# A change to a kernel

A Trainium2 kernel in raw Bass for eight cores. Each change is traced through the code before it is run; then its result is given, and at the end why.

## The inputs

From the reference program:

~~~python
D_MODEL = 1024
BATCH = 8
SEQ = 4096
DEPTH = 1
HEAD_DIM = 64
HEADS_PER_GROUP = 4
DILATION_PATTERNS = ((128, 1), (512, 4), (2048, 16))
N_ATTN_GROUPS = len(DILATION_PATTERNS)
N_ATTN_HEADS = N_ATTN_GROUPS * HEADS_PER_GROUP
ATTN_WIDTH = N_ATTN_HEADS * HEAD_DIM
ATTN_OUT_WIDTH = HEADS_PER_GROUP * HEAD_DIM
N_BUCKETS = 32
MAX_DISTANCE = 2048
SSM_WIDTH = D_MODEL // 2
SSM_GROUP = 16
SSM_GROUPS = SSM_WIDTH // SSM_GROUP
SSM_STATE = 64
DT_MIN = 1e-3
DT_MAX = 1e-1
D_FF = 4 * D_MODEL
ALPHA = (2.0 * DEPTH) ** 0.25
BETA = (8.0 * DEPTH) ** -0.25
LN_EPS = 1e-5
NEG_INF = -1e30
IN_WIDTH = 3 * ATTN_WIDTH + SSM_WIDTH + 2 * D_MODEL
SPLITS = (ATTN_WIDTH, 2 * ATTN_WIDTH, 3 * ATTN_WIDTH, 3 * ATTN_WIDTH + SSM_WIDTH)
kernel_name = "hybrid_s5_dilated_attn_gated_deepnorm"
def setup_inputs(seed: int = 0) -> dict:
    key = jax.random.key(seed)
    ks = jax.random.split(key, 24)
    nrm = jax.random.normal
    sd = D_MODEL ** -0.5
    x = nrm(ks[0], (BATCH, SEQ, D_MODEL), jnp.float32)
    w_in = jnp.concatenate([
        nrm(ks[1], (DEPTH, D_MODEL, 2 * ATTN_WIDTH)) * sd,
        nrm(ks[2], (DEPTH, D_MODEL, ATTN_WIDTH)) * (BETA * sd),
        nrm(ks[3], (DEPTH, D_MODEL, SSM_WIDTH)) * sd,
        nrm(ks[4], (DEPTH, D_MODEL, 2 * D_MODEL)) * sd,
    ], axis=-1)
    b_gate = 0.02 * nrm(ks[5], (DEPTH, 2 * D_MODEL))
    lambda_re = -0.5 + 0.01 * nrm(ks[6], (DEPTH, SSM_GROUPS, SSM_STATE))
    lambda_im = jnp.broadcast_to(math.pi * jnp.arange(SSM_STATE, dtype=jnp.float32),
                                 (DEPTH, SSM_GROUPS, SSM_STATE)) + 0.0
    log_dt = jax.random.uniform(ks[7], (DEPTH, SSM_GROUPS), jnp.float32,
                                math.log(DT_MIN), math.log(DT_MAX))
    bs = (2.0 * SSM_GROUP) ** -0.5
    ssm_b_re = nrm(ks[8], (DEPTH, SSM_GROUPS, SSM_STATE, SSM_GROUP)) * bs
    ssm_b_im = nrm(ks[9], (DEPTH, SSM_GROUPS, SSM_STATE, SSM_GROUP)) * bs
    ssm_c_re = nrm(ks[10], (DEPTH, SSM_GROUPS, SSM_GROUP, SSM_STATE)) * 0.5
    ssm_c_im = nrm(ks[11], (DEPTH, SSM_GROUPS, SSM_GROUP, SSM_STATE)) * 0.5
    ssm_d = nrm(ks[12], (DEPTH, SSM_GROUPS, SSM_GROUP))
    w_glu = nrm(ks[13], (DEPTH, SSM_WIDTH, 2 * SSM_WIDTH)) * SSM_WIDTH ** -0.5
    w_ssm_proj = nrm(ks[14], (DEPTH, SSM_WIDTH, D_MODEL)) * SSM_WIDTH ** -0.5
    rel_bias = 0.1 * nrm(ks[15], (N_BUCKETS, N_ATTN_HEADS))
    w_attn_proj = nrm(ks[16], (DEPTH, ATTN_OUT_WIDTH, D_MODEL)) * ATTN_OUT_WIDTH ** -0.5
    w_out = nrm(ks[17], (DEPTH, D_MODEL, D_MODEL)) * (BETA * sd)
    ln1_g = 1.0 + 0.02 * nrm(ks[18], (DEPTH, D_MODEL))
    ln1_b = 0.02 * nrm(ks[19], (DEPTH, D_MODEL))
    w_up = nrm(ks[20], (DEPTH, D_MODEL, D_FF)) * (BETA * sd)
    w_down = nrm(ks[21], (DEPTH, D_FF, D_MODEL)) * (BETA * D_FF ** -0.5)
    ln2_g = 1.0 + 0.02 * nrm(ks[22], (DEPTH, D_MODEL))
    ln2_b = 0.02 * nrm(ks[23], (DEPTH, D_MODEL))
    return {"x": x, "w_in": w_in, "b_gate": b_gate, "lambda_re": lambda_re,
            "lambda_im": lambda_im, "log_dt": log_dt, "ssm_b_re": ssm_b_re,
            "ssm_b_im": ssm_b_im, "ssm_c_re": ssm_c_re, "ssm_c_im": ssm_c_im,
            "ssm_d": ssm_d, "w_glu": w_glu, "w_ssm_proj": w_ssm_proj,
            "rel_bias": rel_bias, "w_attn_proj": w_attn_proj, "w_out": w_out,
            "ln1_g": ln1_g, "ln1_b": ln1_b, "w_up": w_up, "w_down": w_down,
            "ln2_g": ln2_g, "ln2_b": ln2_b}
~~~

## The kernel

This version passes the check below. Parts that the changes do not touch are left out, as marked.

~~~python
import math
from contextlib import ExitStack
import numpy as np
import concourse.bass as bass
import concourse.mybir as mybir
from concourse.bass_utils import run_bass_kernel_spmd
F32 = mybir.dt.float32
BF16 = mybir.dt.bfloat16
AF = mybir.ActivationFunctionType
ALU = mybir.AluOpType
D = 1024
L = 4096
NCORES = 8
DFF = 4096
INW = 4864
# ... lines 16 to 21 left out
KB = 1024
# ... lines 23 to 29 left out
    return np.where(dist < max_exact, dist, large)
def _layout(items):
    cols, off = {}, 0
    for name, n in items:
# ... lines 34 to 43 stand in the diff
def build_smalls_p(b_gate, lambda_re, lambda_im, log_dt):
    a = np.zeros((128, SP_N), np.float32)
    _put(a, SP_COLS, "ident", np.eye(128, dtype=np.float32))
    _put(a, SP_COLS, "iota", np.broadcast_to(np.arange(512, dtype=np.float32)[None, :], (128, 512)))
    _put(a, SP_COLS, "kvals", np.broadcast_to(
        np.array([1, 2, 3, 4, 5, 6, 7, 8, 7, 6, 5, 4, 3, 2, 1, 0], np.float32)[None, :], (128, 16)))
    _put(a, SP_COLS, "sgn", np.concatenate([np.ones(64), -np.ones(64)])[:, None])
    s_idx = np.arange(128) % 8
    _put(a, SP_COLS, "maskM", (s_idx[None, :] >= s_idx[:, None]).astype(np.float32))
    _put(a, SP_COLS, "bgate", b_gate.reshape(16, 128).T)
    lr, li = lambda_re.T, lambda_im.T
    _put(a, SP_COLS, "lamre", np.concatenate([lr, lr], 0))
# ... lines 56 to 67 stand in the diff
    _put(a, SB_COLS, "b2raw", np.concatenate([bim, bre], 0))
    cre, cim = c_re.transpose(2, 0, 1), c_im.transpose(2, 0, 1)
    _put(a, SB_COLS, "c1raw", np.concatenate([cre, cim], 0))
    _put(a, SB_COLS, "c2", np.concatenate([cim, cre], 0))
    return a
# ... lines 73 to 85 left out
KB = 1024
def build_program():
# ... lines 88 to 91 left out
    def sem(name):
        return es.enter_context(nc.semaphore(name))
    def sems(name, n):
        return [sem(f"{name}{i}") for i in range(n)]
    def sb(name, off, shape, dt=F32):
        n = int(np.prod(shape))
        h = nc.alloc_sbuf_tensor_at(name, [128, n], dt, offset=BASE + off)
        v = h[:, :]
        if len(shape) > 1:
            names = " ".join(f"a{i}" for i in range(len(shape)))
            v = v.rearrange(f"p ({names}) -> p {names}", **{f"a{i}": int(s) for i, s in enumerate(shape)})
        return v
    x_d = dram_in("x", [L, D])
    w_in_d = dram_in("w_in", [D, INW])
    smP_d = dram_in("smalls_p", [128, SP_N])
    smB_d = dram_in("smalls_b", [128, SB_N])
# ... lines 108 to 116 left out
    xT_d = dram_in("xT", [D, L])
    ud_d = nc.dram_tensor("u_scratch", [512, 4096], BF16, kind="Internal").ap()
# ... lines 119 to 126 left out
    def kcp(ap):
        return ap.rearrange("(kc p) j -> p kc j", p=128)
    ps = es.enter_context(nc.psum_tensor("ps", [128, 4096], F32))
    bank = [ps[:, b * 512:(b + 1) * 512] for b in range(8)]
    smP = sb("smP", 0, [SP_N])
    o0 = (SP_N * 4 + 63) // 64 * 64
    identb = sb("identb", o0, [128], BF16)
    rp = sb("rp", o0 + 768, [32])
    f8p = sb("f8p", o0 + 896, [32])
    e_dt = sb("e_dt", o0 + 1024, [32])
    e_a = sb("e_a", o0 + 1152, [32])
    e_b = sb("e_b", o0 + 1280, [32])
    def sp_(name):
        o, n = SP_COLS[name]
        return smP[:, o:o + n]
    ident_f = sp_("ident")
    st6 = sb("st6", o0 + 1408, [4, 12])
    mv = sb("mv", o0 + 1600, [4, 2])
    rstd = sb("rstd", o0 + 1632, [4])
    xT = sb("xT", 6 * KB, [8, L], BF16)
    d_smP = sem("d_smP")
    s_prA, s_prV = sem("prep_act"), sem("prep_dve")
    SEQ = (2, 3, 4, 5, 0, 1)
    NU, NA = 176, 48
    def unit(n):
        if n < NA:
            b, i = n // 6, n % 6
            return ("u", b, i) if i < 4 else ("q", 0, b) if i == 4 else ("k", 0, b)
        k8, i = (n - NA) // 8, (n - NA) % 8
        if i in (0, 2, 4):
            return ("v", 3 * k8 + i // 2, 0)
        x = 5 * k8 + (0, 0, 0, 1, 0, 2, 3, 4)[i]
        return ("q" if x % 16 < 8 else "k", 1 + x // 16, x % 8)
    def evicted(n):
        q = unit(n)[0] == "q"
        return s_ed if q else s_ea, sum((unit(i)[0] == "q") == q for i in range(n + 1))
    def last_unit(kind, seq):
        return max(n for n in range(NU) if unit(n)[0] == kind and unit(n)[1] == seq)
    SLOTS = 18
    def slot_units(i):
        return [NA + j for j in range(128 * i // SLOTS, 128 * (i + 1) // SLOTS)]
    wu = sb("wu", 90 * KB, [8, 512], BF16)
    wqk = [sb(f"wqk{i}", 195 * KB + i * 4 * KB, [8, 256], BF16) for i in range(2)]
    wv = [sb(f"wv{i}", (203, 96)[i] * KB, [8, 256], BF16) for i in range(2)]
# ... lines 171 to 177 stand in the diff
    def dil_of(rho):
# ... lines 179 to 184 stand in the diff
            c = j * 768 + g * 256 + hp * 128
            e.dma_start(out=wqk[seq % 2][:, :, j * 128:(j + 1) * 128], in_=kcp(w_in_d[:, c:c + 128])).then_inc(d_wqk[seq % 2], 16)
    def load_wv(e, gi):
        c = 1536 + ORDER[gi] * 256
        e.dma_start(out=wv[gi % 2], in_=kcp(w_in_d[:, c:c + 256])).then_inc(d_wv[gi % 2], 16)
    def project(e, n):
        kind, a, blk = unit(n)
        bk = bank[n % 4]
        if n >= 4:
            e.wait_ge(*evicted(n - 4))
        if kind == "u":
            if blk == 0:
                e.wait_ge(d_xT[a], 16)
            for kc in range(8):
                m = e.matmul(bk, wu[:, kc, blk * 128:(blk + 1) * 128], xT[:, kc, a * 512:(a + 1) * 512], start=kc == 0, stop=kc == 7)
        elif kind == "v":
            d = DIL[ORDER[a // 16]]
            nblk = 32 // d
            xTd = xT.rearrange("p k (i a d) -> p k d i a", a=128, d=d)
            if a % 16 == 0:
                e.wait_ge(d_wv[a // 16 % 2], 16 * (a // 32 + 1))
            for j in range(2):
                t = 2 * (a % 16) + j
                for kc in range(8):
                    m = e.matmul(bk[:, j * 256:(j + 1) * 256], xTd[:, kc, t // nblk, t % nblk, :], wv[a // 16 % 2][:, kc, :],
                                 start=kc == 0, stop=kc == 7)
        else:
            w = "qk".index(kind)
            if w == 0 and blk == 0:
                e.wait_ge(d_wqk[a % 2], 32 * (a // 2 + 1))
            for kc in range(8):
                m = e.matmul(bk, wqk[a % 2][:, kc, w * 128:(w + 1) * 128], xT[:, kc, blk * 512:(blk + 1) * 512],
                             start=kc == 0, stop=kc == 7)
        m.then_inc(s_un, 1)
    def evict_u(e, n):
        b, m_ = unit(n)[1:]
        e.wait_ge(s_un, n + 1)
        c0 = b % 4 * 64
        e.copy(UTs[b // 4][m_][:, :, c0:c0 + 64], bank[n % 4].rearrange("p (c s) -> p s c", s=8)).then_inc(s_ea, 1)
    def qk_views(n):
        kind, seq, nt = unit(n)
        w = "qk".index(kind)
        d = dil_of(SEQ[seq])
        dst = qk[seq % 2][w].rearrange("p (r j) -> p r j", r=d)[:, :, nt * 512 // d:(nt + 1) * 512 // d]
        return dst, bank[n % 4].rearrange("p (j r) -> p r j", r=d)
    def evict_q(e, n):
        _, seq, nt = unit(n)
        if nt == 0 and seq >= 2:
            e.wait_ge(d_qst[0][seq % 2], 16 * (seq // 2))
        if nt == 0 and seq == 1:
            e.wait_ge(d_ust, 128)
        dst, src = qk_views(n)
        e.wait_ge(s_un, n + 1)
        e.tensor_scalar(dst, src, 0.125, None, ALU.mult).then_inc(s_ed, 1)
    def evict_k(e, n):
        _, seq, nt = unit(n)
# ... lines 241 to 244 left out
        dst, src = qk_views(n)
        e.wait_ge(s_un, n + 1)
        e.copy(dst, src).then_inc(s_ea, 1)
    def evict_v(e, n):
        y = unit(n)[1]
# ... lines 250 to 254 left out
        e.wait_ge(s_un, n + 1)
        src = bank[n % 4].rearrange("p (t q b c) -> p t q b c", t=2, q=2, b=2)
        for hp in range(2):
            dst = VSt[w % 2][:, hp, y % 2 * 2:y % 2 * 2 + 2, :].rearrange("p t (b c) -> p t b c", b=3)[:, :, 0:3:2, :]
            m = e.copy(dst, src[:, :, hp])
        m.then_inc(s_ea, 1)
        if y % 2:
            e.wait_ge(*evicted(n))
            t0 = (w % 8) * 4
            e.dma_start(out=v_d[w // 8].rearrange("q p t c -> p q t c")[:, :, t0:t0 + 4, :], in_=VSt[w % 2]).then_inc(d_vst[w % 2], 16)
    MT, L1b, L2b, WS1T, WS2T = [[sb(f"{nm}{i}", (134, 70)[i] * KB + k * 4 * KB, [16, 128], BF16) for i in range(2)]
# ... lines 266 to 281 stand in the diff
        o, n = SB_COLS[name]
        return smB[:, o:o + n]
    g16 = "p (g h) -> p g h"
# ... lines 285 to 294 stand in the diff
    fl = "p g h s -> p g (h s)"
    def outer_in(tab, k0, vec, g0):
        return (tab[:, g0:g0 + GB, None, k0:k0 + 8].to_broadcast([128, GB, 16, 8]),
                vec[:, g0:g0 + GB, :, None].to_broadcast([128, GB, 16, 8]))
    def of_groups(m, g0):
# ... lines 300 to 327 stand in the diff
        for k in range(5 * gb, 5 * gb + 5):
            tab, k0, vec = OUT[k % 5][3:]
            if k >= 2:
                e.wait_ge(s_cb, k - 1)
            a, b = outer_in(tab, k0, vec, gb * GB)
            e.tensor_tensor(outB[k % 2], a, b, ALU.mult).then_inc(s_ob, 1)
# ... lines 334 to 341 stand in the diff
        e.activation(magp, argm, AF.Exp).then_inc(s_sa, 1)
        e.activation(magn, argm, AF.Exp, scale=-1.0).then_inc(s_sa, 1)
        e.wait_ge(s_sv, 12)
        e.activation(s16, msf, AF.Sin, scale=-TWO_PI).then_inc(s_sa, 1)
# ... lines 346 to 352 stand in the diff
        def chained(ins):
            nonlocal n
            ins.then_inc(s_sv, 1)
            n += 1
            e.wait_ge(s_sv, n)
        def bc(v):
            return v[:, :, None].to_broadcast([128, 32, 16])
        e.wait_ge(d_smP, 16)
        e.tensor_copy(identb, ident_f).then_inc(s_prV, 1)
        e.wait_ge(s_prA, 1)
        e.tensor_tensor(e_a, sp_("lamre"), e_dt, ALU.mult).then_inc(s_prV, 1)
        e.wait_ge(s_prA, 2)
        e.tensor_tensor(e_a, sp_("lamim"), e_dt, ALU.mult).then_inc(s_prV, 1)
        e.wait_ge(s_prV, 3)
        e.tensor_scalar(e_a, e_a, 8.0, 1.0 / (2.0 * math.pi), ALU.mult, ALU.mult).then_inc(s_prV, 1)
        e.wait_ge(s_prV, 4)
        e.tensor_scalar(e_b, e_a, MAGIC, -MAGIC, ALU.add, ALU.add).then_inc(s_prV, 1)
        e.wait_ge(s_prV, 5)
# ... lines 371 to 377 stand in the diff
        chained(e.tensor_tensor(t32a, lamre, lamre, ALU.mult))
        chained(e.tensor_tensor(t32b, lamim, lamim, ALU.mult))
        chained(e.tensor_tensor(den, t32a, t32b, ALU.add))
        chained(e.reciprocal(den, den))
        chained(e.tensor_tensor(argm, bc(lrdt), kvb, ALU.mult))
        chained(e.tensor_tensor(turns, bc(th), kvb, ALU.mult))
        chained(e.tensor_scalar(turns, turns, 1.0 / (2.0 * math.pi), None, ALU.mult))
        e.wait_ge(s_sa, 3)
        chained(e.tensor_scalar(argm, turns, MAGIC, -MAGIC, ALU.add, ALU.add))
        chained(e.tensor_tensor(fr, turns, argm, ALU.subtract))
        chained(e.scalar_tensor_tensor(msf, fr, 0.5, fr, ALU.is_gt, ALU.subtract))
        chained(e.tensor_scalar(turns, fr, 0.25, None, ALU.add))
        e.wait_ge(s_sa, 4)
        chained(e.scalar_tensor_tensor(msf, turns, 0.5, turns, ALU.is_gt, ALU.subtract))
        e.wait_ge(s_sa, 5)
        chained(e.tensor_tensor(Pc, magp, c16, ALU.mult))
        chained(e.tensor_tensor(Ps, magp, s16, ALU.mult))
        chained(e.tensor_tensor(Nc, magn, c16, ALU.mult))
        chained(e.tensor_tensor(Ns, magn, s16, ALU.mult))
        abre, abim = Pc[:, :, 0], Ps[:, :, 0]
        chained(e.tensor_scalar(t32a, abre, -1.0, None, ALU.add))
        chained(e.tensor_tensor(t32b, t32a, lamre, ALU.mult))
        chained(e.tensor_tensor(kre, abim, lamim, ALU.mult))
        chained(e.tensor_tensor(kre, kre, t32b, ALU.add))
        chained(e.tensor_tensor(kre, kre, den, ALU.mult))
        chained(e.tensor_tensor(t32b, t32a, lamim, ALU.mult))
# ... lines 404 to 409 stand in the diff
        chained(e.tensor_tensor(tx, bc(kim), b2, ALU.mult))
        chained(e.tensor_tensor(Xb, Xb, tx, ALU.subtract))
        chained(e.tensor_tensor(Yb, bc(kre), b2, ALU.mult))
# ... lines 413 to 419 stand in the diff
            a, b = outer_in(tab, k0, vec, g0)
            if k >= 2:
                e.wait_ge(s_cb, k - 1)
            e.tensor_tensor(outA[k % 2], a, b, ALU.mult).then_inc(s_oa, 1)
# ... lines 424 to 457 stand in the diff
    t1s, t2s = sb("t1s", R4 + 22 * KB, [512]), sb("t2s", R4 + 24 * KB, [512])
    wss = [sb(f"wss{i}", R4 + (26 + 2 * i) * KB, [512]) for i in range(2)]
    V1s = [sb(f"V1s{i}", R4 + 30 * KB + i * 1088, [520], BF16) for i in range(2)]
    V2s = [sb(f"V2s{i}", R4 + 30 * KB + 2176 + i * 1088, [520], BF16) for i in range(2)]
    Ug = [sb(f"Ug{i}", R4 + 35 * KB + i * KB, [512], BF16) for i in range(4)]
    yG = [sb(f"yG{i}", R4 + 39 * KB + i * KB, [512], BF16) for i in range(2)]
    iota = sp_("iota")
    d_ug, d_yg = sems("d_ug", 4), sems("d_yg", 2)
    s_tv, s_ta, s_tp = sem("tab_dve"), sem("tab_act"), sem("tab_pool")
    s_pz, s_sd, s_sp, s_py, s_ga, s_vz = (sem("chunk_in"), sem("scan_dve"), sem("scan_pool"), sem("chunk_out"),
                                          sem("gelu"), sem("v_zeroed"))
# ... lines 469 to 479 stand in the diff
        if g >= 2:
            e.wait_ge(s_ta, 3 * (g - 2) + 2)
        e.wait_ge(s_tv, 3 * g + 1)
        e.tensor_scalar(f, tA, MAGIC, -MAGIC, ALU.add, ALU.add).then_inc(s_tv, 1)
        e.wait_ge(s_tv, 3 * g + 2)
        e.tensor_tensor(f, tA, f, ALU.subtract).then_inc(s_tv, 1)
    def tab_act(e, g):
# ... lines 487 to 490 left out
        e.activation(cs[:, 1, :], f, AF.Sin, scale=TWO_PI).then_inc(s_ta, 1)
        e.activation(cs[:, 0, :], f, AF.Sin, scale=TWO_PI / 2.0).then_inc(s_ta, 1)
        e.wait_ge(s_ta, 3 * g + 2)
        e.activation(cs[:, 0, :], cs[:, 0, :], AF.Square).then_inc(s_ta, 1)
    def tab_pool(e, g):
        e.wait_ge(s_ta, 3 * g + 3)
        e.tensor_scalar(tcs[g % 4][:, 0, :], tcs[g % 4][:, 0, :], -2.0, 1.0, ALU.mult, ALU.add).then_inc(s_tp, 1)
    def chunk_in(e, g):
        e.wait_ge(d_ug[g % 4], 16 * (g // 4 + 1))
# ... lines 500 to 506 stand in the diff
    def scan_dve(e, g):
        cs, ws = tcs[g % 4], wss[g % 2]
        e.wait_ge(s_pz, g + 1)
# ... lines 510 to 512 left out
        e.tensor_tensor(t1s, bank[4], cs[:, 0, :], ALU.mult).then_inc(s_sd, 1)
        e.tensor_tensor(t2s, bank[5], cs[:, 1, :], ALU.mult).then_inc(s_sd, 1)
        e.wait_ge(s_sd, 4 * g + 2)
        e.tensor_tensor(t1s, t1s, t2s, ALU.add).then_inc(s_sd, 1)
# ... lines 517 to 519 left out
        e.tensor_tensor_scan(ws, rp[:, g:g + 1].to_broadcast([128, 512]), t1s, 0.0, ALU.mult, ALU.add).then_inc(s_sd, 1)
# ... lines 521 to 528 left out
    def chunk_out(e, g):
        bk, gg = bank[6 + g % 2], g % 16
# ... lines 531 to 534 left out
        e.matmul(bk, MT[g // 16][:, gg, :], Ug[g % 4], start=True, stop=False)
        e.wait_ge(s_sp, 2 * (g + 1))
        e.matmul(bk, L1b[g // 16][:, gg, :], V1s[g % 2][:, 7:519], start=False, stop=False)
        e.matmul(bk, L2b[g // 16][:, gg, :], V2s[g % 2][:, 7:519], start=False, stop=True).then_inc(s_py, 1)
    def gelu(e, g):
        e.wait_ge(s_py, g + 1)
        if g >= 2:
            e.wait_ge(d_yg[g % 2], 16 * (g // 2))
        e.activation(yG[g % 2], bank[6 + g % 2], AF.Gelu_apprx_tanh).then_inc(s_ga, 1)
    def store_y(e, g):
# ... lines 545 to 556 stand in the diff
            for h in range(2):
                if 0 <= a < 32:
# ... lines 559 to 566 stand in the diff
                    project(e, n)
    def evict_act(e, n):
        kind = unit(n)[0]
        if kind == "u":
            evict_u(e, n)
        elif kind == "k":
            evict_k(e, n)
        elif kind == "v":
            evict_v(e, n)
    def act_first(e):
        act_poles(e)
# ... lines 578 to 599 stand in the diff
                store_y(e, c)
                store_y(e, c + 1)
            for n in js[6:]:
                evict_act(e, n)
    def dve_first(e):
# ... lines 605 to 610 stand in the diff
            a = 2 * (i - 1)
            if 0 <= a < 32:
                scan_dve(e, a)
# ... lines 614 to 633 stand in the diff
        load_wqk(e, 1)
        load_wv(e, 0)
        for gb in range(NGB):
# ... lines 637 to 648 stand in the diff
                scan_pool(e, a)
            if i < 16:
                tab_pool(e, 2 * i)
            if 0 <= a < 32:
# ... lines 653 to 655 left out
            for seq in range(3, 6):
                if last_unit("k", seq - 2) in slot_units(i):
                    e.wait_ge(s_un, last_unit("k", seq - 2) + 1)
                    load_wqk(e, seq)
            if last_unit("k", 4) in slot_units(i):
                e.wait_ge(s_un, last_unit("k", 4) + 1)
                load_bias(e, 0)
                load_bias(e, 1)
            if last_v(0) in slot_units(i):
                e.wait_ge(s_un, last_v(0) + 1)
                load_wv(e, 2)
    def last_v(gi):
        return last_unit("v", 16 * gi + 15)
    def sp_first(e):
        def store_u(half):
            e.wait_ge(*evicted(6 * (4 * half + 3) + 3))
            for m in range(4):
                dst = ud_d[m * 128:(m + 1) * 128].rearrange("p (s c) -> p s c", s=8)[:, :, half * 256:(half + 1) * 256]
                e.dma_start(out=dst, in_=UTs[half][m]).then_inc(d_ust, 16)
        def load_ug(g):
            if g >= 4:
                e.wait_ge(s_py, g - 3)
            e.dma_start(out=Ug[g % 4], in_=ud_d[g * 16:(g + 1) * 16].rearrange("h (s c) -> (h s) c", s=8)).then_inc(d_ug[g % 4], 16)
# ... lines 679 to 686 stand in the diff
        store_qk(0, 1)
        e.wait_ge(d_ust, 128)
        e.wait_ge(s_tv, 1)
# ... lines 690 to 708 left out
    d_bias, d_qkr, d_vr, d_YT = sems("d_bias", 2), sems("d_qkr", 2), sems("d_vr", 2), sem("d_YT")
    d_den, d_dcp, d_rec, d_Rb, d_y = sem("d_den"), sems("d_dcp", 2), sem("d_rec"), sems("d_Rb", 2), sems("d_y", 2)
    s_sc, s_ex, s_pv, s_acc = sem("scores"), sem("exp"), sem("pv"), sem("acc_dve")
    s_rcp, s_nrm = sem("den_recip"), sem("att_normed")
    def load_bias(e, rho):
        e.dma_start(out=bb[rho % 2], in_=biasT_d[rho]).then_inc(d_bias[rho % 2], 16)
    def score_part(e, rho, s):
# ... lines 716 to 729 left out
        S = bank[G % 2 * 2:G % 2 * 2 + 2]
        qT, kT = qk[rho % 2]
        for h in range(2):
            e.matmul(S[h], identb, bb[rho % 2][:, h, None, :].to_broadcast([128, 2, 256]), start=True, stop=False)
        for j in range(2):
            t = 2 * s + j
            nq = 128 if t % nblk == nblk - 1 else 256
            for h in range(2):
                hs = slice(h * 64, (h + 1) * 64)
# ... lines 739 to 741 left out
    def pv_part(e, rho, s):
# ... lines 743 to 749 left out
        bk = bank[4 + G % 2].rearrange("p (h j a) -> p h j a", h=2, j=2)
# ... lines 751 to 767 left out
    def act_att(e):
        for G in range(96):
# ... lines 770 to 772 left out
            e.activation(PT[G % 3].rearrange("p h c -> p (h c)"), ps[:, G % 2 * 1024:G % 2 * 1024 + 1024], AF.Exp).then_inc(s_ex, 1)
    def acc_part(e, rho, s):
# ... lines 775 to 779 left out
        src = bank[4 + G % 2].rearrange("p (h j a) -> p h j a", h=2, j=2)
# ... lines 781 to 785 left out
        else:
            e.tensor_tensor(accd, accd, src, ALU.add).then_inc(s_acc, 1)
# ... lines 788 to 792 left out
    def norm_piece(e, n):
        a = acc[n // 4]
        ps_ = slice(n % 4 * 1024, (n % 4 + 1) * 1024)
# ... lines 796 to 809 left out
    def pool_att(e):
# ... lines 811 to 813 left out
        e.dma_start(out=wg, in_=kcp(w_glu_d)).then_inc(d_wg, 16)
        e.dma_start(out=wsp, in_=kcp(wsp_d)).then_inc(d_wsp, 16)
# ... lines 816 to 820 left out
        e.dma_start(out=wap, in_=kcp(wap_d)).then_inc(d_wap, 16)
# ... lines 822 to 829 left out
    def den_out(e, n):
        ps_ = slice(n % 4 * 1024, (n % 4 + 1) * 1024)
# ... lines 832 to 839 left out
    def rec_out(e, n):
# ... lines 841 to 845 left out
        for h in range(2):
            e.dma_start(out=Rb[n % 2][h * 64:(h + 1) * 64, :], in_=rec_d[n, h:h + 1, :].to_broadcast([64, 1024])).then_inc(d_Rb[n % 2], 16)
# ... lines 848 to 852 left out
    def sp_att(e):
# ... lines 854 to 874 left out
        for n in range(8):
# ... lines 876 to 882 left out
            if n == 3:
# ... lines 884 to 886 left out
                e.dma_start(out=YT, in_=kcp(yd_d)).then_inc(d_YT, 16)
# ... lines 888 to 910 left out
    bgate = sp_("bgate")
    d_wg, d_wsp, d_wap, d_wgt, d_wout = sem("d_wg"), sem("d_wsp"), sem("d_wap"), sems("d_wgt", 4), sems("d_wout", 2)
    d_xTb, d_yb, d_x, d_hs, d_hb = sems("d_xTb", 2), sems("d_yb", 2), sems("d_x", 4), sems("d_hs", 4), sems("d_hb", 2)
    d_lnr = sem("d_lnr")
    s_pg, s_ag, s_gl = sem("glu_matmul"), sem("glu_sigmoid"), sem("glu_done")
    s_pm, s_am, s_dm = sem("merge_matmul"), sem("merge_sigmoid"), sem("merge_dve")
    s_po, s_do = sem("out_matmul"), sem("out_added")
    s_st, s_sq, s_rc = sem("ln_stats"), sem("ln_sqrt"), sem("ln_recip")
    s_ap, s_hc = sem("ln_applied"), sem("h_cast")
# ... lines 920 to 923 left out
    d_wup, d_wdn, d_hT, d_h, d_out = sems("d_wup", 8), sems("d_wdn", 8), sems("d_hT", 2), sems("d_h", 4), sems("d_out", 4)
    sq = [sb(f"sq{i}", i * 2 * KB, [512]) for i in range(2)]
    s_as = sem("up_square")
    s_pu, s_du, s_pd, s_dd = sem("up_matmul"), sem("up_squared"), sem("down_matmul"), sem("down_added")
    NB = 8
    def gate_piece(e, q):
        for k, c in enumerate((2816 + q * 256, 3840 + q * 256)):
            e.dma_start(out=wgt[q][:, :, k, :], in_=kcp(w_in_d[:, c:c + 256])).then_inc(d_wgt[q], 16)
    def load_xT(e, b):
        e.dma_start(out=xTb[b % 2], in_=kcp(xT_d)[:, :, b * 512:(b + 1) * 512]).then_inc(d_xTb[b % 2], 16)
# ... lines 934 to 936 left out
    def load_up(e, p):
        e.dma_start(out=wup[p], in_=kcp(wup_d[:, p * 512:(p + 1) * 512])).then_inc(d_wup[p], 16)
    def load_down(e, p):
        oh, kq = p // 4, p % 4
        e.dma_start(out=wdn[p], in_=kcp(wdn_d[kq * 1024:(kq + 1) * 1024, oh * 512:(oh + 1) * 512])).then_inc(d_wdn[p], 16)
    def pool_mix(e):
        e.wait_ge(s_sc, 96)
        gate_piece(e, 2)
        e.dma_start(out=wout[0], in_=kcp(wout_d[:, 0:512])).then_inc(d_wout[0], 16)
        e.wait_ge(s_nrm, 16)
        e.dma_start(out=wout[1], in_=kcp(wout_d[:, 512:1024])).then_inc(d_wout[1], 16)
# ... lines 948 to 982 left out
    def pe_mix(e):
# ... lines 984 to 1000 left out
        for b in range(NB):
# ... lines 1002 to 1034 left out
            for o in range(8):
# ... lines 1036 to 1040 left out
                for kc in range(8):
                    m = e.matmul(bank[o], mrg[:, kc, t * 128:(t + 1) * 128], wout[oh][:, kc, :], start=kc == 0, stop=kc == 7)
                m.then_inc(s_po, 1)
    def cast(e, n):
# ... lines 1045 to 1047 left out
        e.copy(hbf[n % 2], xh[n % 4]).then_inc(s_hc, 1)
# ... lines 1049 to 1053 left out
    def act_mix(e):
        def glu(b):
            for q in range(4 * b, 4 * b + 4):
# ... lines 1057 to 1059 left out
                e.activation(sgs[q % 2], bank[(q % 4) * 2 + 1], AF.Sigmoid).then_inc(s_ag, 1)
        glu(0)
        for b in range(NB):
            for m_ in range(8):
                Q = b * 8 + m_
                bk = bank[(Q % 2) * 4:(Q % 2) * 4 + 4]
# ... lines 1066 to 1068 left out
                e.activation(gsb[Q % 2], bk[0], AF.Sigmoid, bias=bgate[:, m_:m_ + 1]).then_inc(s_am, 1)
                e.wait_ge(s_pm, 4 * Q + 2)
                e.activation(gab[Q % 2], bk[1], AF.Sigmoid, bias=bgate[:, 8 + m_:9 + m_]).then_inc(s_am, 1)
# ... lines 1072 to 1088 left out
    def apply(e, n):
# ... lines 1090 to 1102 left out
        e.scalar_tensor_tensor(xb, xb, mv[:, t, 0:1], lnr[0], ALU.subtract, ALU.mult).then_inc(s_ap, 1)
        e.wait_ge(s_rc, NB + n - 31 if n >= 32 else n // 4 + 1)
        e.wait_ge(s_ap, 2 * n + 1)
        e.scalar_tensor_tensor(xb, xb, rstd[:, t:t + 1], lnr[1], ALU.mult, ALU.add).then_inc(s_ap, 1)
    def dve_mix(e):
        def glu(b):
            for q in range(4 * b, 4 * b + 4):
# ... lines 1110 to 1112 left out
                e.tensor_tensor(Y2b[:, m_, :].rearrange("p (c t) -> p t c", t=8), bank[m_ * 2].rearrange("p (t c) -> p t c", t=8),
                                sgs[q % 2].rearrange("p (t c) -> p t c", t=8), ALU.mult).then_inc(s_gl, 1)
        glu(0)
        for b in range(NB):
            for m_ in range(8):
                Q = b * 8 + m_
                bk = bank[(Q % 2) * 4:(Q % 2) * 4 + 4]
# ... lines 1120 to 1129 left out
                e.tensor_tensor(mrg[:, m_, :], gs, ga, ALU.add).then_inc(s_dm, 1)
# ... lines 1131 to 1140 left out
            for o in range(8):
# ... lines 1142 to 1146 left out
                e.scalar_tensor_tensor(xo, xo, ALPHA, bank[o], ALU.mult, ALU.add).then_inc(s_do, 1)
# ... lines 1148 to 1183 left out
    def pe_mlp(e):
        e.wait_ge(s_do, 64)
        for b in range(NB):
            e.wait_ge(d_hT[b % 2], 16 * (b // 2 + 1))
            for k in range(32):
# ... lines 1189 to 1195 left out
                for kc in range(8):
                    m = e.matmul(bank[k % 8], wup[k // 4][:, kc, (k % 4) * 128:(k % 4 + 1) * 128], hT[b % 2][:, kc, :],
                                 start=kc == 0, stop=kc == 7)
                m.then_inc(s_pu, 1)
            for i, (t, oh) in enumerate(down_order(b)):
                e.wait_ge(s_du, 32 * b + 25 + i)
                for kc in range(32):
                    if b == 0 and t == 0 and kc % 8 == 0:
                        e.wait_ge(d_wdn[oh * 4 + kc // 8], 16)
                    if i == 0 and kc in (24, 28):
                        e.wait_ge(s_du, 32 * b + kc + 4)
                    m = e.matmul(bank[i], a1[:, kc, t * 128:(t + 1) * 128], wdn[oh * 4 + kc // 8][:, kc % 8, :],
                                 start=kc == 0, stop=kc == 31)
                m.then_inc(s_pd, 1)
    def dve_mlp(e):
        for b in range(NB):
            for k in range(32):
# ... lines 1213 to 1216 left out
                e.scalar_tensor_tensor(a1[:, k, :], bank[k % 8], 0.0, sq[k % 2], ALU.is_gt, ALU.mult).then_inc(s_du, 1)
                if k % 8 == 3:
                    apply(e, 28 + 4 * b + k // 8)
            for i, (t, oh) in enumerate(down_order(b)):
# ... lines 1221 to 1224 left out
                e.scalar_tensor_tensor(xo, xo, ALPHA, bank[i], ALU.mult, ALU.add).then_inc(s_dd, 1)
# ... lines 1226 to 1229 left out
    def act_mlp(e):
        e.wait_ge(s_am, 128)
        for b in range(NB):
            for k in range(32):
# ... lines 1234 to 1237 left out
                e.activation(sq[k % 2], bank[k % 8], AF.Square).then_inc(s_as, 1)
# ... lines 1239 to 1275 left out
            sp_mix(e)
            sp_mlp(e)
    es.close()
    return nc
# ... lines 1280 to 1287 stand in the diff
    shared = {
        "w_in": np.ascontiguousarray(g("w_in")[0]), "smalls_p": smP, "smalls_b": smB,
        "w_glu": np.ascontiguousarray(g("w_glu")[0]), "bias_t": biasT,
        "w_ssm_proj": np.ascontiguousarray(g("w_ssm_proj")[0]),
# ... lines 1292 to 1296 left out
    return [dict(shared, x=np.ascontiguousarray(x[b]), xT=np.ascontiguousarray(x[b].T)) for b in range(x.shape[0])]
# ... lines 1298 to 1305 left out
~~~

## The check

Each version is built for the chip and then run in the instruction-level simulator with its race detector on. The run must end, and the outputs must be finite and agree with the reference within bounds. A version can fail by a data race, a semaphore race, a deadlock, NaN or inf, wrong values, a read of memory that it has not written, or a refusal by the build. The simulator fills memory that was never written with NaN and refuses most reads of bytes that still belong to an earlier tile. The race detector takes semaphore waits and drains, with what follows from them, as order. Queue order serves between TensorE's matmuls and transposes, except in the row-tile case below; on another engine it does not order a compute instruction's write after an earlier compute instruction's read, whatever the distance. It also counts as data races, when nothing orders them, two engines on one PSUM bank and 32-partition quadrant, reads included; two matmuls from different row tiles of one tiling mode into one bank and quadrant; and two Pool instructions in which different Q7 cores both read or both write the same 16 partitions, the cores being counted from each operand's start partition. A wait on an engine's compute instruction covers its earlier compute instructions. Most reads of SBUF or PSUM bytes last written under another tensor's name are refused, padding included.

## Change 1, to the kernel above

~~~diff
--- before.py
+++ after.py
@@ -34,10 +34,10 @@
         cols[name] = (off, n)
         off += n
     return cols, off
-SP_COLS, SP_N = _layout((("ident", 128), ("iota", 512), ("kvals", 16), ("sgn", 1), ("maskM", 128),
-                         ("bgate", 16), ("lamre", 32), ("lamim", 32), ("logdt", 32)))
-SB_COLS, SB_N = _layout((("lamre", 32), ("lamim", 32), ("logdt", 32), ("drep", 32),
-                         ("b1", 512), ("b2raw", 512), ("c1raw", 512), ("c2", 512)))
+SP_COLS, SP_N = _layout((("ident", 128), ("kvals", 16), ("sgn", 1), ("lamre", 32), ("lamim", 32), ("logdt", 32),
+                         ("bgate", 16), ("iota", 512), ("maskM", 128)))
+SP_EARLY = SP_COLS["iota"][0]
+SB_COLS, SB_N = _layout((("drep", 32), ("b1", 512), ("b2raw", 512), ("c1raw", 512), ("c2", 512)))
 def _put(a, cols, name, v):
     o, n = cols[name]
     a[:, o:o + n] = np.asarray(v, np.float32).reshape(128, n)
@@ -56,12 +56,8 @@
     _put(a, SP_COLS, "lamim", np.concatenate([li, li], 0))
     _put(a, SP_COLS, "logdt", np.broadcast_to(log_dt[None, :], (128, 32)))
     return a
-def build_smalls_b(lambda_re, lambda_im, log_dt, b_re, b_im, c_re, c_im, d_skip):
+def build_smalls_b(b_re, b_im, c_re, c_im, d_skip):
     a = np.zeros((128, SB_N), np.float32)
-    lr, li = lambda_re.T, lambda_im.T
-    _put(a, SB_COLS, "lamre", np.concatenate([lr, lr], 0))
-    _put(a, SB_COLS, "lamim", np.concatenate([li, li], 0))
-    _put(a, SB_COLS, "logdt", np.broadcast_to(log_dt[None, :], (128, 32)))
     _put(a, SB_COLS, "drep", np.repeat(d_skip.T, 8, axis=0))
     bre, bim = b_re.transpose(1, 0, 2), b_im.transpose(1, 0, 2)
     _put(a, SB_COLS, "b1", np.concatenate([bre, bim], 0))
@@ -171,7 +167,7 @@
     UTs = [[sb(f"UTs{half}{m}", (70, 118)[half] * KB + m * 4 * KB, [8, 256], BF16) for m in range(4)] for half in range(2)]
     VSt = [sb(f"VSt{i}", 90 * KB + i * 3 * KB, [2, 4, 192], BF16) for i in range(2)]
     qk = [[sb(f"{'qk'[w]}T{i}", 102 * KB + i * 16 * KB + w * 8 * KB, [L], BF16) for w in range(2)] for i in range(2)]
-    d_wu, d_xT, d_wqk, d_wv = sem("d_wu"), sems("d_xT", 8), sems("d_wqk", 2), sems("d_wv", 2)
+    d_wu, d_xT, d_wqk, d_wv = sems("d_wu", 2), sems("d_xT", 8), sems("d_wqk", 2), sems("d_wv", 2)
     d_ust, d_vst = sem("d_ust"), sems("d_vst", 2)
     d_qst = [sems("d_qst", 2), sems("d_kst", 2)]
     s_un, s_ea, s_ed, s_one = sem("unit_matmul"), sem("unit_copied_act"), sem("unit_copied_dve"), sem("v_ones")
@@ -179,6 +175,18 @@
         return DIL[ORDER[rho % 3]]
     def load_x(e, b):
         e.dma_start(out=xT[:, :, b * 512:(b + 1) * 512], in_=kcp(xT_d)[:, :, b * 512:(b + 1) * 512]).then_inc(d_xT[b], 16)
+    def load_first(e, half):
+        k = slice(half * 4, half * 4 + 4)
+        e.dma_start(out=wu[:, k, :], in_=kcp(w_in_d[:, 2304:2816])[:, k, :]).then_inc(d_wu[half], 16)
+        e.dma_start(out=xT[:, k, 0:512], in_=kcp(xT_d)[:, k, 0:512]).then_inc(d_wu[half], 16)
+    def project_first(e):
+        for half in range(2):
+            e.wait_ge(d_wu[half], 32)
+            for n in range(4):
+                for kc in range(half * 4, half * 4 + 4):
+                    m = e.matmul(bank[n], wu[:, kc, n * 128:(n + 1) * 128], xT[:, kc, 0:512], start=kc == 0, stop=kc == 7)
+                if half:
+                    m.then_inc(s_un, 1)
     def load_wqk(e, seq):
         hp, g = SEQ[seq] // 3, ORDER[SEQ[seq] % 3]
         for j in range(2):
@@ -266,16 +274,22 @@
                                 for k, nm in enumerate(("MT", "L1b", "L2b", "WS1T", "WS2T"))]
     R4 = 154 * KB
     smB = sb("smB", R4, [SB_N])
-    argm, magp, magn, turns, fr, msf, c16, s16 = [sb(nm, R4 + 8704 + i * 2 * KB, [32, 16]) for i, nm in enumerate(
+    argm, magp, magn, turns, fr, msf, c16, s16 = [sb(nm, R4 + SB_N * 4 + i * 2 * KB, [32, 16]) for i, nm in enumerate(
         ("argm", "magp", "magn", "turns", "fr", "msf", "c16", "s16"))]
     Pc, Ps, Nc, Ns, Xb, Yb = argm, magp, turns, magn, fr, msf
     GB = 4
-    o4 = R4 + 8704 + 16 * KB
+    o4 = R4 + SB_N * 4 + 16 * KB
     outA = [sb(f"outA{i}", o4 + i * 2 * KB, [GB, 16, 8]) for i in range(2)]
     outB = [sb(f"outB{i}", o4 + 4 * KB + i * 2 * KB, [GB, 16, 8]) for i in range(2)]
-    AB1f, L1f, WSf = [sb(nm, o4 + (8 + 2 * i) * KB, [GB, 16, 8]) for i, nm in enumerate(("AB1f", "L1f", "WSf"))]
-    mtmp = [sb(f"mtmp{i}", o4 + 14 * KB + i * 512, [128]) for i in range(2)]
-    dt_, lrdt, th, den, t32a, t32b, kre, kim = [sb(nm, o4 + 15 * KB + i * 128, [32]) for i, nm in enumerate(
+    def sb_at(name):
+        return R4 + SB_COLS[name][0] * 4
+    AB1f = [sb(f"AB1f{i}", (o4 + 8 * KB, sb_at("b1"))[i], [GB, 16, 8]) for i in range(2)]
+    L1f = [sb(f"L1f{i}", (o4 + 10 * KB, sb_at("b2raw"))[i], [GB, 16, 8]) for i in range(2)]
+    WS1f = [sb(f"WS1f{i}", (o4 + 12 * KB, sb_at("c1raw"))[i], [GB, 16, 8]) for i in range(2)]
+    WS2f = [sb(f"WS2f{i}", (o4 + 14 * KB, R4 + SB_N * 4 + 12 * KB)[i], [GB, 16, 8]) for i in range(2)]
+    mtmp = [sb(f"mtmp{i}", (o4 + 8 * KB, sb_at("b1"))[i], [GB, 128]) for i in range(2)]
+    dg = [sb(f"dg{i}", (98 + 2 * i) * KB, [GB, 128]) for i in range(2)]
+    dt_, lrdt, th, den, t32a, t32b, kre, kim = [sb(nm, o4 + 16 * KB + i * 128, [32]) for i, nm in enumerate(
         ("dt", "lrdt", "th", "den", "t32a", "t32b", "kre", "kim"))]
     tx = sb("tx", o4, [32, 16])
     def sb_(name):
@@ -285,10 +299,11 @@
     b1, b2raw = sb_("b1").rearrange(g16, g=32), sb_("b2raw").rearrange(g16, g=32)
     c1raw, c2 = sb_("c1raw").rearrange(g16, g=32), sb_("c2").rearrange(g16, g=32)
     b2, c1 = c16, s16
-    d_smB = sem("d_smB")
+    d_smQ, d_smB = sem("d_smQ"), sem("d_smB")
     s_sv, s_sa = sem("setup_dve"), sem("setup_act")
     s_oa, s_ob, s_cb = sem("outer_dve"), sem("outer_pool"), sem("outer_joined")
-    s_pw, s_mt, s_mm, s_ws, s_lb = sem("setup_pe"), sem("mt_masked"), sem("mt_done"), sem("ws_copied"), sem("l1_copied")
+    s_pw, s_mt, s_mm, s_ws, s_lb, s_dg = (sem("setup_pe"), sem("mt_masked"), sem("mt_done"), sem("ws_copied"),
+                                          sem("l1_copied"), sem("skip_diag"))
     NGB = 32 // GB
     OUT = ((Nc, 0, Xb, Ns, 0, Yb), (Pc, 0, c1, Ps, 0, c2), (Ps, 0, c1, Pc, 0, c2),
            (Pc, 8, Xb, Ps, 8, Yb), (Ps, 8, Xb, Pc, 8, Yb))
@@ -300,28 +315,35 @@
         return m[g0 // 16][:, g0 % 16:g0 % 16 + GB, :]
     def pe_matrices(e, gb):
         e.wait_ge(s_cb, 5 * gb + 2)
+        if gb >= 2:
+            e.wait_ge(s_mt, gb - 1)
         for g in range(GB):
-            m_ = gb * GB + g
-            if m_ >= 2:
-                e.wait_ge(s_mt, m_ - 1)
-            e.matmul(bank[4 + g % 2][:, 0:128], AB1f[:, g].rearrange("p h s -> p (h s)"),
-                     L1f[:, g].rearrange("p h s -> p (h s)"), start=True, stop=True).then_inc(s_pw, 1)
-        for k in range(2):
+            m = e.matmul(bank[4 + gb % 2][:, g * 128:(g + 1) * 128], AB1f[gb % 2][:, g].rearrange("p h s -> p (h s)"),
+                         L1f[gb % 2][:, g].rearrange("p h s -> p (h s)"), start=True, stop=True)
+        m.then_inc(s_pw, 1)
+        for k, WSf in enumerate((WS1f, WS2f)):
             e.wait_ge(s_cb, 5 * gb + 4 + k)
             if gb:
                 e.wait_ge(s_ws, 2 * gb - 1 + k)
             for j in range(GB):
-                t = e.transpose(bank[6 + k][:, j * 128:(j + 1) * 128], WSf[:, j].rearrange("p h s -> p (h s)"), ident_f)
+                t = e.transpose(bank[6 + k][:, j * 128:(j + 1) * 128], WSf[gb % 2][:, j].rearrange("p h s -> p (h s)"), ident_f)
             t.then_inc(s_pw, 1)
     def act_matrices(e, gb):
         g0 = gb * GB
+        o_ = SB_COLS["drep"][0]
         e.wait_ge(s_cb, 5 * gb + 2)
         if g0 == 16:
             e.wait_ge(d_ust, 64)
-        e.copy(of_groups(L1b, g0), L1f.rearrange(fl)).then_inc(s_lb, 1)
+        e.copy(of_groups(L1b, g0), L1f[gb % 2].rearrange(fl)).then_inc(s_lb, 1)
+        if gb >= 2:
+            e.wait_ge(s_mm, gb - 1)
+        for j in range(GB):
+            t = e.activation(dg[gb % 2][:, j, :], ident_f, AF.Copy, scale=smB[:, o_ + g0 + j:o_ + g0 + j + 1])
+        t.then_inc(s_dg, 1)
+    def act_rows(e, gb):
         for k, dst in enumerate((WS1T, WS2T)):
-            e.wait_ge(s_pw, 6 * gb + 5 + k)
-            e.copy(of_groups(dst, g0), bank[6 + k].rearrange("p (j q) -> p j q", j=GB)).then_inc(s_ws, 1)
+            e.wait_ge(s_pw, 3 * gb + 2 + k)
+            e.copy(of_groups(dst, gb * GB), bank[6 + k].rearrange("p (j q) -> p j q", j=GB)).then_inc(s_ws, 1)
     def pool_matrices(e, gb):
         if gb == 0:
             e.wait_ge(s_sv, 35)
@@ -334,8 +356,7 @@
     def act_poles(e):
         e.wait_ge(d_smP, 16)
         e.activation(e_dt, sp_("logdt"), AF.Exp).then_inc(s_prA, 1)
-        e.wait_ge(d_smB, 16)
-        e.activation(dt_, sb_("logdt"), AF.Exp).then_inc(s_sa, 1)
+        e.activation(dt_, sp_("logdt"), AF.Exp).then_inc(s_sa, 1)
         e.wait_ge(s_prV, 2)
         e.activation(rp, e_a, AF.Exp, scale=8.0).then_inc(s_prA, 1)
         e.wait_ge(s_sv, 7)
@@ -346,7 +367,7 @@
         e.wait_ge(s_sv, 14)
         e.activation(c16, msf, AF.Sin, scale=-TWO_PI).then_inc(s_sa, 1)
     def dve_poles(e):
-        lamre, lamim = sb_("lamre"), sb_("lamim")
+        lamre, lamim = sp_("lamre"), sp_("lamim")
         sgn = sp_("sgn")
         kvb = sp_("kvals")[:, None, :].to_broadcast([128, 32, 16])
         n = 0
@@ -371,7 +392,6 @@
         e.tensor_tensor(e_b, e_a, e_b, ALU.subtract).then_inc(s_prV, 1)
         e.wait_ge(s_prV, 6)
         e.scalar_tensor_tensor(f8p, e_b, 0.0, e_b, ALU.is_lt, ALU.add).then_inc(s_prV, 1)
-        e.wait_ge(d_smB, 16)
         e.wait_ge(s_sa, 1)
         chained(e.tensor_tensor(lrdt, lamre, dt_, ALU.mult))
         chained(e.tensor_tensor(th, lamim, dt_, ALU.mult))
@@ -404,6 +424,7 @@
         chained(e.tensor_tensor(kim, abim, lamre, ALU.mult))
         chained(e.tensor_tensor(kim, kim, t32b, ALU.subtract))
         chained(e.tensor_tensor(kim, kim, den, ALU.mult))
+        e.wait_ge(d_smB, 16)
         chained(e.tensor_scalar(b2, b2raw, sgn, None, ALU.mult))
         chained(e.tensor_scalar(c1, c1raw, sgn, None, ALU.mult))
         chained(e.tensor_tensor(Xb, bc(kre), b1, ALU.mult))
@@ -413,7 +434,6 @@
         chained(e.tensor_tensor(tx, bc(kim), b1, ALU.mult))
         chained(e.tensor_tensor(Yb, Yb, tx, ALU.add))
     def dve_matrices(e, gb):
-        o_ = SB_COLS["drep"][0]
         g0, k = gb * GB, gb * 5
         def outer(k):
             tab, k0, vec = OUT[k % 5][:3]
@@ -424,34 +444,34 @@
             e.wait_ge(s_oa, k + 1)
             e.wait_ge(s_ob, k + 1)
             return outA[k % 2], outB[k % 2]
-        if gb:
-            e.wait_ge(s_pw, 6 * (gb - 1) + 4)
-            e.wait_ge(s_lb, gb)
         A, B = outer(k)
-        e.tensor_tensor(AB1f, A, B, ALU.add).then_inc(s_cb, 1)
+        if gb >= 2:
+            e.wait_ge(s_mm, gb - 1)
+        e.tensor_tensor(AB1f[gb % 2], A, B, ALU.add).then_inc(s_cb, 1)
         A, B = outer(k + 1)
-        e.tensor_tensor(L1f, A, B, ALU.subtract).then_inc(s_cb, 1)
+        if gb >= 2:
+            e.wait_ge(s_lb, gb - 1)
+        e.tensor_tensor(L1f[gb % 2], A, B, ALU.subtract).then_inc(s_cb, 1)
         A, B = outer(k + 2)
         if g0 == 16:
             e.wait_ge(d_ust, 64)
         e.scalar_tensor_tensor(of_groups(L2b, g0), A.rearrange(fl), -1.0, B.rearrange(fl),
                                ALU.mult, ALU.subtract).then_inc(s_cb, 1)
         A, B = outer(k + 3)
-        if gb:
-            e.wait_ge(s_pw, 6 * gb)
-        e.tensor_tensor(WSf, A, B, ALU.subtract).then_inc(s_cb, 1)
-        for g in range(GB):
-            m_ = g0 + g
-            e.wait_ge(s_pw, 6 * gb + g + 1)
-            if m_ >= 2:
-                e.wait_ge(s_mm, m_ - 1)
-            e.tensor_tensor(mtmp[g % 2], bank[4 + g % 2][:, 0:128], sp_("maskM"), ALU.mult).then_inc(s_mt, 1)
-            e.wait_ge(s_mt, m_ + 1)
-            e.scalar_tensor_tensor(MT[m_ // 16][:, m_ % 16, :], ident_f, smB[:, o_ + m_:o_ + m_ + 1], mtmp[g % 2],
-                                   ALU.mult, ALU.add).then_inc(s_mm, 1)
+        if gb >= 2:
+            e.wait_ge(s_pw, 3 * (gb - 2) + 3)
+        e.tensor_tensor(WS1f[gb % 2], A, B, ALU.subtract).then_inc(s_cb, 1)
         A, B = outer(k + 4)
-        e.wait_ge(s_pw, 6 * gb + 5)
-        e.tensor_tensor(WSf, A, B, ALU.add).then_inc(s_cb, 1)
+        e.tensor_tensor(WS2f[gb % 2], A, B, ALU.add).then_inc(s_cb, 1)
+    def dve_mask(e, gb):
+        e.wait_ge(s_pw, 3 * gb + 1)
+        if gb == 0:
+            e.wait_ge(d_smQ, 16)
+        e.tensor_tensor(mtmp[gb % 2], bank[4 + gb % 2].rearrange("p (g q) -> p g q", g=GB),
+                        sp_("maskM")[:, None, :].to_broadcast([128, GB, 128]), ALU.mult).then_inc(s_mt, 1)
+        e.wait_ge(s_mt, gb + 1)
+        e.wait_ge(s_dg, gb + 1)
+        e.tensor_tensor(of_groups(MT, gb * GB), mtmp[gb % 2], dg[gb % 2], ALU.add).then_inc(s_mm, 1)
     tA = sb("tA", R4, [512])
     tF = [sb(f"tF{i}", R4 + (2 + 2 * i) * KB, [512]) for i in range(2)]
     tcs = [sb(f"tcs{i}", R4 + (6 + 4 * i) * KB, [2, 512]) for i in range(4)]
@@ -469,11 +489,7 @@
     def tab_dve(e, g):
         f = tF[g % 2]
         if g == 0:
-            e.wait_ge(s_pw, 6 * NGB)
-            e.wait_ge(s_ws, 2 * NGB)
-            e.wait_ge(s_lb, NGB)
-            e.wait_ge(s_cb, 5 * NGB)
-            e.wait_ge(s_mm, 32)
+            e.wait_ge(d_smQ, 16)
         else:
             e.wait_ge(s_tv, 3 * g)
         e.tensor_scalar(tA, iota, f8p[:, g:g + 1], None, ALU.mult).then_inc(s_tv, 1)
@@ -500,7 +516,7 @@
         if g:
             e.wait_ge(s_sd, 4 * (g - 1) + 2)
         else:
-            e.wait_ge(s_mt, 32)
+            e.wait_ge(s_mm, NGB)
             e.wait_ge(s_ws, 2 * NGB)
         e.matmul(bank[4], WS1T[g // 16][:, g % 16, :], Ug[g % 4], start=True, stop=True)
         e.matmul(bank[5], WS2T[g // 16][:, g % 16, :], Ug[g % 4], start=True, stop=True).then_inc(s_pz, 1)
@@ -545,12 +561,12 @@
         e.wait_ge(s_ga, g + 1)
         e.dma_start(out=yd_d[g * 16:(g + 1) * 16].rearrange("h (t c) -> (h t) c", t=8), in_=yG[g % 2]).then_inc(d_yg[g % 2], 16)
     def pe_first(e):
-        e.wait_ge(d_wu, 16)
+        project_first(e)
         for b in range(8):
-            for n in range(6 * b, 6 * b + 6):
+            for n in range(6 * b + (4 if b == 0 else 0), 6 * b + 6):
                 project(e, n)
-            if b:
-                pe_matrices(e, b - 1)
+                if b >= 2 and n == 6 * b + 3:
+                    pe_matrices(e, b - 2)
         for i in range(SLOTS):
             js = slot_units(i)
             a, c = 2 * (i - 1), 2 * (i - 2)
@@ -559,8 +575,8 @@
                     chunk_in(e, a + h)
                 for n in js[4 * h:4 * h + 2]:
                     project(e, n)
-                if i == 0 and h == 0:
-                    pe_matrices(e, NGB - 1)
+                if i == 0:
+                    pe_matrices(e, NGB - 2 + h)
                 if 0 <= c < 32:
                     chunk_out(e, c + h)
                 for n in js[4 * h + 2:4 * h + 4]:
@@ -578,22 +594,28 @@
         for b in range(8):
             for n in range(6 * b, 6 * b + 6):
                 evict_act(e, n)
-            if b:
-                act_matrices(e, b - 1)
+                if b >= 2 and n == 6 * b + 3:
+                    act_rows(e, b - 2)
+            act_matrices(e, b)
         for i in range(SLOTS):
             js = slot_units(i)
             c = 2 * (i - 2)
             for n in js[0:2]:
                 evict_act(e, n)
             if i == 0:
-                act_matrices(e, NGB - 1)
+                act_rows(e, NGB - 2)
             for n in js[2:4]:
                 evict_act(e, n)
+            if i == 0:
+                for n in js[4:6]:
+                    evict_act(e, n)
+                act_rows(e, NGB - 1)
             if i < 16:
                 tab_act(e, 2 * i)
                 tab_act(e, 2 * i + 1)
-            for n in js[4:6]:
-                evict_act(e, n)
+            if i:
+                for n in js[4:6]:
+                    evict_act(e, n)
             if 0 <= c < 32:
                 gelu(e, c)
                 gelu(e, c + 1)
@@ -605,6 +627,8 @@
         dve_poles(e)
         for b in range(8):
             evict_q(e, 6 * b + 4)
+            if b >= 2:
+                dve_mask(e, b - 2)
             dve_matrices(e, b)
         for i in range(SLOTS):
             js = slot_units(i)
@@ -614,20 +638,26 @@
             for n in js[0:2]:
                 if unit(n)[0] == "q":
                     evict_q(e, n)
+            if i == 0:
+                dve_mask(e, NGB - 2)
+                for n in js[2:6]:
+                    if unit(n)[0] == "q":
+                        evict_q(e, n)
+                dve_mask(e, NGB - 1)
             if i < 16:
                 tab_dve(e, 2 * i)
                 tab_dve(e, 2 * i + 1)
-            for n in js[2:4]:
+            for n in js[2:4] if i else ():
                 if unit(n)[0] == "q":
                     evict_q(e, n)
             if 0 <= a < 32:
                 scan_dve(e, a + 1)
-            for n in js[4:]:
+            for n in js[4 if i else 6:]:
                 if unit(n)[0] == "q":
                     evict_q(e, n)
     def pool_first(e):
-        load_x(e, 0)
-        e.dma_start(out=wu, in_=kcp(w_in_d[:, 2304:2816])).then_inc(d_wu, 16)
+        load_first(e, 0)
+        load_first(e, 1)
         load_wqk(e, 0)
         for b in range(1, 8):
             load_x(e, b)
@@ -637,12 +667,13 @@
             pool_matrices(e, gb)
         e.wait_ge(s_un, NA)
         load_wqk(e, 2)
-        load_wv(e, 1)
         for v in VSt:
             e.memset(v[:, :, :, 64:128], 1.0).then_inc(s_one, 1)
         for i in range(SLOTS):
             a = 2 * (i - 1)
             if i == 1:
+                e.wait_ge(s_mm, NGB)
+                load_wv(e, 1)
                 for v in V1s + V2s:
                     e.memset(v[:, 0:8], 0.0).then_inc(s_vz, 1)
             if 0 <= a < 32:
@@ -679,8 +710,10 @@
         def store_qk(seq, w):
             e.wait_ge(*evicted(last_unit("qk"[w], seq)))
             e.dma_start(out=qk_d[seq, w], in_=qk[seq % 2][w]).then_inc(d_qst[w][seq % 2], 16)
-        e.dma_start(out=smP, in_=smP_d).then_inc(d_smP, 16)
+        e.dma_start(out=smP[:, 0:SP_EARLY], in_=smP_d[:, 0:SP_EARLY]).then_inc(d_smP, 16)
+        e.wait_ge(d_wu[0], 32)
         e.dma_start(out=smB, in_=smB_d).then_inc(d_smB, 16)
+        e.dma_start(out=smP[:, SP_EARLY:], in_=smP_d[:, SP_EARLY:]).then_inc(d_smQ, 16)
         store_u(0)
         store_u(1)
         store_qk(0, 0)
@@ -1280,8 +1313,7 @@
 def make_in_maps(inputs):
     g = lambda k: np.asarray(inputs[k], np.float32)
     smP = build_smalls_p(g("b_gate")[0], g("lambda_re")[0], g("lambda_im")[0], g("log_dt")[0])
-    smB = build_smalls_b(g("lambda_re")[0], g("lambda_im")[0], g("log_dt")[0], g("ssm_b_re")[0],
-                         g("ssm_b_im")[0], g("ssm_c_re")[0], g("ssm_c_im")[0], g("ssm_d")[0])
+    smB = build_smalls_b(g("ssm_b_re")[0], g("ssm_b_im")[0], g("ssm_c_re")[0], g("ssm_c_im")[0], g("ssm_d")[0])
     biasT = build_bias_tables(g("rel_bias"))
     lnrows = np.stack([np.broadcast_to(g(k)[0][None, :], (128, D)) for k in ("ln1_g", "ln1_b", "ln2_g", "ln2_b")])
     lnrows = np.ascontiguousarray(lnrows, np.float32)
~~~

### Trace

1. Diff in order.
- Layout: SP columns are reordered, with `SP_EARLY` at iota. SB loses lamre, lamim and logdt.
- `build_smalls_b` and its call follow the layout.
- `d_wu` becomes two semaphores. `load_first` and `project_first` fill banks 0-3 in two halves.
- Setup buffers: offsets move to `R4 + SB_N * 4`. `AB1f`, `L1f`, `WS1f`, `WS2f`, `mtmp` and `dg` are doubled. The small vectors move to `o4 + 16 * KB`.
- `d_smQ` and `s_dg` are new. `s_pw` now counts 3 per group block.
- `act_matrices` is split from `act_rows`, and `dve_mask` is split off. MT is formed from `mtmp` and `dg`.
- The poles read `sp_`, and the `d_smB` wait moves down.
- `tab_dve(0)` loses five waits, and `chunk_in` waits on `s_mm`.
- The PE, ACT and DVE loops are reordered. Pool delays `load_wv(1)`. SP splits the smalls load.

2. Layout counts. Early SP columns are 128+16+1+32+32+32+16 = 257, so `SP_EARLY` = 257. Then iota 512 and maskM 128 give `SP_N` = 897, unchanged. ident, kvals, sgn, lamre, lamim, logdt and bgate are all early, covered by `d_smP`. iota is guarded by `d_smQ` in `tab_dve(0)`, and maskM by `d_smQ` in `dve_mask(0)`. `SB_N` = 32 + 4·512 = 2080, or 8320 bytes (before: 8704).

3. `project_first`: each half waits for 32, the sum of its two DMAs on its own semaphore, so a partial count cannot stand in. Bank n gets start at kc=0 and stop at kc=7. The four groups sit in four banks, so no group clears another's bits. `s_un` reaches 4, and `project` resumes at n=4 with `evicted(0)`. Counts agree. `project` for blk 0 of a=0 would wait on `d_xT[0]`, which nothing now increments, but n=0..3 are skipped. Units 4 and 5 read only columns 0:512, and all later blocks are waited for in order by the u units. This closes.

4. Setup buffer addresses, in bytes from BASE. R4 = 154·1024 = 157696. `argm`..`s16` run from R4+8320 to R4+24704, so o4 = R4+24704 = 182400. outA and outB take o4 to o4+8192. `AB1f0`, `L1f0`, `WS1f0` and `WS2f0` take o4+8K to o4+16K. The eight small vectors start at o4+16384 = 198784 and take 128 bytes each: dt 198784, lrdt 198912, th 199040, den 199168, t32a 199296, t32b 199424, kre 199552, kim 199680, ending at 199808.

5. Who owns 199680? `wqk = [sb(f"wqk{i}", 195 * KB + i * 4 * KB, ...)]`: 195·1024 = 199680. So `kim` lies exactly on the first 128 bytes of `wqk0`, that is kc=0, columns 0:64, the first q weights. Before the change the vectors ended at R4+8704+16384+16384 = 199168, below 199680. The growth is 640 bytes (1024 more for the move to 16 KB, 384 less for smB), which passes the 512-byte gap by 128.

6. Is the overlap ordered? Pool issues `load_first(e, 0)`, `load_first(e, 1)`, `load_wqk(e, 0)`, and `load_wqk` has no wait. Its j=0 DMA writes `wqk[0][:, :, 0:128]` on `d_wqk[0]`. DVE writes `kim` three times: `tensor_tensor(kim, abim, lamre, ...)`, the subtract, then the multiply by `den`. Up to there DVE waits on `d_smP`, `s_prA`, `s_prV`, `s_sa` and its own `s_sv`. None follows from `d_wqk[0]`. `e.wait_ge(d_smB, 16)` comes after the writes, and its chain through `d_wu[0]` does not include `load_wqk` either. The DMA write and the DVE writes therefore race on every schedule. PE also reads these bytes at unit 4 (`w == 0 and blk == 0` waits `d_wqk[0]` only), unordered with DVE's `kim` accesses. If `kim` lands after the weights, that matmul reads bytes last written under another name. The unordered pair of writes comes before that read.

7. Other new overlays. `AB1f1`, `L1f1` and `WS1f1` cover b1, b2raw and c1raw. Their last reads are in `dve_poles`, whose ops each wait on `s_sv`, before block 1 writes. `WS2f1` at R4+8320+12288 is `c16`, i.e. `b2`, also finished. `mtmp` over `AB1f`: its write waits `s_pw >= 3*gb+1`, after the PE reads, and the next `AB1f` write waits `s_mm >= gb-1`. For gb=2 that is `s_mm` 1, the add of block 0. Closed.

8. `dg` at 98-102 KB: `wu` ends at 98 KB and `qkT0` starts at 102 KB. `wv1` is 96-100 KB, which meets `dg0`; `load_wv(e, 1)` waits `s_mm >= 8` first. The ACT rewrite at gb>=2 waits `s_mm >= gb-1`. The `AF.Copy` scale is a [128,1] operand and is legal.

9. Removed waits in `tab_dve(0)`: `s_pw`, `s_ws`, `s_lb`, `s_cb`, `s_mm`. Which still hold? `dve_mask(7)` waits `s_pw >= 22`, `s_mt >= 8` and `s_dg >= 8`; the last covers ACT's earlier `L1f` copy and the drep reads. The two groups of transposes of block 7 give `s_pw` 23 and 24 and are not covered. `WS1f1` is at R4+128+4096 = R4+4224 to R4+6272. `tF1` is at R4+4096 to R4+6144. `tab_dve(1)` writes `tF[1]` after only `s_tv` waits (g<2 skips `s_ta`). The evictions of slot 0 before it reach n=53, which PE issues before `pe_matrices(7)`. So DVE's `tF1` write is unordered with PE's transpose reads of `WS1f[1]`: a second race, at the end of setup.

10. `tF0` (R4+2048 to R4+4096) touches only `AB1f1` and `L1f1`, both covered. ACT's `tcs` writes follow `act_rows(7)`, which waits `s_pw >= 24`. That one closes.

11. Deadlock check: PE in slot 0 runs units 48, 49, block 6, units 50-53, block 7. DVE masks block 6 after units 48-49 and block 7 after unit 53. ACT does its rows likewise. Block 7 needs `s_mt >= 6`, which `dve_mask(5)` gives. No cycle appears in the printed lines.

12. Weighing. The `kim`/`wqk0` overlap is certain on every schedule and comes early: a DMA write and a DVE write on the same 128 bytes with no wait between. The `tF1`/`WS1f[1]` pair comes later and is of the same kind. Wrong-name reads would only follow. The forecast is a data race.

Verdict before the run: it fails with a data race (chance of passing: 3 in 100).

### Result

The version failed with a data race.

~~~text
RaceCondition: Single-core race (core 0)
WRITE(kim_115) without proper synchronization with prior op READ(wqk0_55) which is PE instruction #33, but this WRITE is only synchronized with PE instructions through #0.
Prior Instruction I-243 :  PE Matmult out=[dt.float32@ps_set:[[4096, 128], [1, 512]]] in=[dt.bfloat16@xT_53_set:[[32768, 128], [1, 512]], dt.bfloat16@wqk0_55_set:[[2048, 128], [1, 128]]] start_tensor_calc=True stop_tensor_calc=False tile_size=(128, 128) tile_position=(0, 0) 
Current Instruction I-13544 : DVE TensorTensor out=[dt.float32@kim_115_set:[[32, 128], [1, 32]]] in=[dt.float32@magp_85_set:[[512, 128], [16, 32]], dt.float32@smP_43_set+145:[[897, 128], [1, 32]]] op=AluOpType.mult  update:S[setup_dve]++1
~~~

## Trying a fix

Steps 5 and 6 found it: the DVE write of `kim_115` (I-13544) meets PE's unordered read of `wqk0_55` (I-243). `kim` needs bytes below 195 KB; `dt`'s are free by then. Step 9's race needs its waits back, including one for `mtmp[1]` under `tA`.

~~~diff
--- before.py
+++ after.py
@@ -290,5 +290,5 @@
     mtmp = [sb(f"mtmp{i}", (o4 + 8 * KB, sb_at("b1"))[i], [GB, 128]) for i in range(2)]
     dg = [sb(f"dg{i}", (98 + 2 * i) * KB, [GB, 128]) for i in range(2)]
-    dt_, lrdt, th, den, t32a, t32b, kre, kim = [sb(nm, o4 + 16 * KB + i * 128, [32]) for i, nm in enumerate(
+    dt_, lrdt, th, den, t32a, t32b, kre, kim = [sb(nm, o4 + 16 * KB + i % 7 * 128, [32]) for i, nm in enumerate(
         ("dt", "lrdt", "th", "den", "t32a", "t32b", "kre", "kim"))]
     tx = sb("tx", o4, [32, 16])
@@ -491,4 +491,6 @@
         if g == 0:
             e.wait_ge(d_smQ, 16)
+            e.wait_ge(s_pw, 3 * NGB)
+            e.wait_ge(s_mm, NGB)
         else:
             e.wait_ge(s_tv, 3 * g)
~~~

Seven vectors end at 199680, exactly where `wqk0` starts. `kim` takes `dt`'s bytes after `s_sa` and the chained `s_sv` waits. `s_pw` 24 covers the last transposes, and through them `s_cb` 40; `s_mm` 8 covers the last `mtmp[1]` read. Both counts are reached without any table work, so no cycle is expected. The left-out lines and another hidden overlay remain the risk, a modest one. Chance of passing: 85 in 100.

The patched version passed the check.

The run confirms that the patched version passes the simulator; it was not run on a chip. It cures the overlap by reusing `dt`'s bytes. No run tested the `s_pw` and `s_mm` waits alone, so neither is proven needed by a run. The patch gives up the overlap of the first table's work with the last transposes. By the printed lines, `tA` and `tF0` need only `s_mm`; the `s_pw` wait could stand before `tF1` is written, at a count of 23.

## Why change 1 failed

The check's rule decides the case: between two engines, only waits, drains and what follows from them are order. Before the change the eight vectors ended at 199168, 512 bytes short of the weights, and that gap protected them.

The same rule covers `tF1` over `WS1f[1]`. For `tA` over `mtmp[1]` both accesses are DVE's, and there queue order does not place a write after an earlier read.

A chip is harmed too: later q matmuls can take `kim` bits as weights, or the weight load can overwrite `kim`. The Trainium skill's architecture overview calls unsynced concurrent access to the same memory a real hazard. Not run.

The trace in hindsight. Step 5 decided it, and its addresses recount correctly. The message names PE's read of `wqk0`, not the DMA write that step 6 put first; step 6 also named that read as unordered. Its "waits `d_wqk[0]` only" is too strong: `project` also waits `evicted(0)` at unit 4, and ACT makes that copy after `act_poles`, so PE follows DVE's `s_sv` 14. The writes of `kim` come later, so the race stands.

Step 1 says that `mtmp` is doubled, but it already had two buffers; each grew from `[128]` to `[GB, 128]`.

Step 10's first sentence is false: `tF0` "touches only `AB1f1` and `L1f1`". `mtmp1` lies at R4+128 to R4+2176 and also meets `tF0`. More important, it meets `tA` at R4 to R4+2048, which the failing version writes without an `s_mm` wait while the last MT add may still read `mtmp1`. The trace missed that third race.

Step 9's race of `tF1` against `WS1f1` follows from the code, but no message shows it. In the patched version `e.wait_ge(s_mm, NGB)` closes the `mtmp1` race, and `e.wait_ge(s_pw, 3 * NGB)` the `WS1f1` one.

To carry over. When a change grows or shifts buffers placed at hand-written offsets, add up the last byte of the packed run against the next fixed buffer. When waits are removed, list every buffer laid over the bytes written next, same-engine reads included.
